# A change to a kernel

A Trainium2 kernel in raw Bass. Each change is traced through the code before it is run; then its result is given, and at the end why.

## The inputs

From the reference program:

~~~python
D_MODEL = 1024
BATCH = 1
SEQ = 256
DEPTH = 2
CHUNK = 64
N_MIXERS = 2
N_A_LAYERS = (DEPTH + 1) // 2
N_B_LAYERS = DEPTH // 2
EPS = 1e-6
RET_HEADS = 4
RET_QK_DIM = D_MODEL // RET_HEADS
RET_V_DIM = 2 * RET_QK_DIM
RET_V_WIDTH = RET_HEADS * RET_V_DIM
RET_IN_WIDTH = 2 * D_MODEL + 2 * RET_V_WIDTH
ROPE_BASE = 10000.0
SGU_BLOCK = 128
SGU_GROUPS = 8
SGU_FFN = 6 * D_MODEL
SGU_HALF = SGU_FFN // 2
SGU_GROUP_DIM = SGU_HALF // SGU_GROUPS
PEER_HEADS = 8
PEER_NKEYS = 128
PEER_EXPERTS = PEER_NKEYS * PEER_NKEYS
PEER_KEY_DIM = 256
PEER_HALF = PEER_KEY_DIM // 2
PEER_TOPK = 16
PEER_TOKEN_BLOCK = 128
DEPTH_2 = 1
MEM_LEN = 256
ATT_WIDTH = D_MODEL // 2
HEAD_DIM = 64
N_ATT_HEADS = ATT_WIDTH // HEAD_DIM
CONV_WIDTH = D_MODEL - ATT_WIDTH
CONV_K = 3
DILATED_PATTERNS = ((128, 1), (512, 4), (2048, 16))
N_MEM_HEADS = 4
MEM_HEAD_DIM = D_MODEL // N_MEM_HEADS
D_FF = 4 * D_MODEL
NORM_EPS = 1e-6
NEG_INF = -1e30
IN_COLS = 3 * ATT_WIDTH + 3 * CONV_WIDTH
def setup_inputs(seed=0):
    out = dict(first_inputs(seed))
    for name, value in second_inputs(seed + 1).items():
        if name != "x":
            out[name + "_2"] = value
    return out
def setup_inputs(seed=0):
    import zlib
    import numpy as np
    out = dict(_drawn_inputs(seed))
    spreads = {}
    factors = {'sgu_b_in': 4.619,
     'sgu_ln_g': 4.043,
     'sgu_ln_b': 7.774,
     'g_mix_2': 3.757,
     'g_attn_out_2': 8.0,
     'g_conv_out_2': 8.0,
     'g_xattn_2': 8.0,
     'g_mem_2': 8.0,
     'g_mlp_2': 4.993,
     'g_final_2': 2.736}
    for name, (base, spread) in spreads.items():
        noise = np.random.default_rng([zlib.crc32(name.encode()), seed]).standard_normal(out[name].shape)
        drawn = base * np.exp(spread * noise) if base else spread * noise
        out[name] = __import__('jax').numpy.asarray(drawn.astype(out[name].dtype))
    for name, factor in factors.items():
        out[name] = (out[name] * factor).astype(out[name].dtype)
    return out
~~~

## The kernel

This version passes the check below. Parts that the changes do not touch are left out, as marked.

~~~python
import collections
from contextlib import ExitStack
import numpy as np
import concourse.bass as bass
from concourse import mybir
F32 = mybir.dt.float32
F32R = mybir.dt.float32r
BF16 = mybir.dt.bfloat16
I32 = mybir.dt.int32
U32 = mybir.dt.uint32
ALU = mybir.AluOpType
ACT = mybir.ActivationFunctionType
AX_X = mybir.AxisListType.X
P = 128
D = 1024
S = 256
TT = S // P
KD = D // P
# ... lines 19 to 21 left out
RET_QK = D // RET_HEADS
# ... lines 23 to 83 left out
    at, before, held = [], [], {}
# ... lines 85 to 96 left out
MODS = [(0, 1), (0, 0), (1, 0), (1, 1), (0, 2), (0, 3), (0, 4), (0, 5), (1, 2), (1, 3), (1, 4), (1, 5)]
MOD = {name: v for v, name in enumerate(MODS)}
STAGED = (6 * [[("arena", 20480), ("arena", 21504), ("mod", 4), ("mod", 5)]])[2:] + 2 * [[("arena", 20480), ("arena", 21504), ("arena", 17920), ("arena", 18944)]] \
    + 2 * [[("arena", 24576), ("mod", 4), ("mod", 5)]] + [[("arena", 24576), ("mod", 5)], [("arena", 21504), ("arena", 22528), ("arena", 23552)]]
SUMMED = [0, 1, 2, 3, 4, 5, 3, 3, 4, 5]
def ada_places():
    place, before, held = [], [], {}
    for v, allowed in enumerate(STAGED):
        free = sorted(allowed, key=lambda a: held.get(a, -1))
        for k in range(KD):
            place.append(free[k % len(free)])
            before.append(held.get(place[-1]))
            held[place[-1]] = v * KD + k
    return place, before
RET_ADAS = [(0, 0)] + 3 * [(1, 1)] + 6 * [(2, 2)] + [(2, 2), (2, 1)]
# ... lines 112 to 117 stand in the diff
    out = [("ret_in", c) for c in range(11)] + [("ret_y", 0), ("ret_y", 1), ("ret_in", 11), ("ret_y", 2), ("ret_y", 3)] + [("ret_out", c) for c in range(2)]
    out += [("query", 0, c) for c in range(4)] + [("peer", 0, t) for t in range(TT)]
    out += [("sgu_v", c) for c in range(6)] + [("sgu_u", c) for c in range(6)] + [("sgu_out", c) for c in range(2)]
# ... lines 121 to 126 left out
def small_in_order():
    def turned(n):
        return [("hT", n, t, g) for t, g in (sorted(ALL, key=lambda p: p[1]) if n in BY_HALVES else ALL)]
    def mods(*vs):
        return [("mod", v, half) for v in vs for half in range(2)]
# ... lines 132 to 149 left out
def two_blocks(nc, w, out):
    MATS = matrices(w)
    blocks, first_block_of = [], {}
    for name, ap, kt, ns in MATS:
        inner = len(ns) if name == ("w_out",) else 1
        for n in ns:
            first_block_of[name + (n,)] = len(blocks) + (n if inner > 1 else ns.index(n) * (kt // BK))
        places = [(n, kb) for n in ns for kb in k_order(name, kt)]
        for n, kb in sorted(places, key=lambda place: place[1]) if inner > 1 else places:
            blocks.append(ap[n, kb].rearrange("p (k n) -> p k n", k=BK))
    SUM = sums_in_order()
    SMALL = small_in_order()
# ... lines 162 to 192 left out
    with ExitStack() as ctx:
        def sb(name, shape, dt=F32):
            return ctx.enter_context(nc.sbuf_tensor(name, shape, dt))
        def sem(name):
            return ctx.enter_context(nc.semaphore(name))
        mod_base = (nc.sbuf_base + 31) // 32 * 32
        mod = sb("mod", [P, 2, 3, D])
        ring_base = (nc.sbuf_base + 31) // 32 * 32
        ring = sb("ring", [P, R, BK, BN])
        arena_base = (nc.sbuf_base + 31) // 32 * 32
        ARENA = 25600
        arena = sb("arena", [P, ARENA])
# ... lines 205 to 216 stand in the diff
        ms = sb("ms", [P, TT])
        eps = sb("eps", [P, 2])
        root = sb("root", [P, TT])
        rstd = sb("rstd", [P, TT])
        hp = [sb("head_even", [P, 8]), sb("head_odd", [P, 8])]
        hs = hp[0]
        col = sb("col", [P, 89])
        first_cols = sb("first_cols", [P, 2, KD])
        def at(name, offset, *shape, dt=F32):
            assert offset + int(np.prod(shape)) <= ARENA, name
            return nc.alloc_sbuf_tensor_at(name, [P, *shape], dt, offset=arena_base + 4 * offset)[:]
        hT_high, hT_low = at("hT_high", 0, KD, S, dt=F32R), at("hT_low", 2048, KD, S, dt=F32R)
# ... lines 229 to 234 stand in the diff
        r_ygT = (at("r_yg_high", 4096, 16, S, dt=F32R), at("r_yg_low", 8192, 16, S, dt=F32R))
        r_v, r_h, r_g = at("r_v", 8192, TT, 2048), at("r_h", 4096, TT, D), at("r_g", 12288, TT, 2048)
# ... lines 237 to 240 left out
        early_raw = [at("early_scores", 6144, BK, BN), nc.alloc_sbuf_tensor_at("early_mod", [P, BK, BN], F32, offset=mod_base + 12288)[:]]
        early_low = [at("early_scores_low", 6144, BK, BN, dt=F32R), nc.alloc_sbuf_tensor_at("early_mod_low", [P, BK, BN], F32R, offset=mod_base + 12288)[:]]
# ... lines 243 to 246 left out
        high_rows = [nc.alloc_sbuf_tensor_at(f"uv_high{i}", [P, 2, D], F32, offset=high_base + 8192 * (2 + i))[:] for i in range(2)]
        uv_rows = arena_rows + high_rows + [spare[:]]
        p_h = nc.alloc_sbuf_tensor_at("p_h", [P, TT, D], F32, offset=gain_base)[:]
# ... lines 250 to 265 left out
        s_stats = nc.alloc_sbuf_tensor_at("s_stats", [P, TT, 6, 6], F32, offset=junk_base)[:]
        s_mean = nc.alloc_sbuf_tensor_at("s_mean", [P, TT, 2], F32, offset=junk_base + 4 * 72)[:]
        m_h = nc.alloc_sbuf_tensor_at("m_h", [P, TT, D], F32, offset=mod_base)[:]
        m_kT = nc.alloc_sbuf_tensor_at("m_kT", [P, KD, S], F32, offset=mod_base + 8192)[:]
        m_v = nc.alloc_sbuf_tensor_at("m_v", [P, TT, D], F32, offset=mod_base)[:]
        m_row_gain = nc.alloc_sbuf_tensor_at("m_row_gain", [P, D], F32, offset=mod_base + 8192)[:]
# ... lines 272 to 284 left out
        part, ss_last = ms, hp[1][:, 0:TT]
        final_gain, mix_gain, x_gain, f_gain, out_gain = gain[:, 0, :], mod[:, 1, 1, :], gain[:, 1, :], gain[:, 0, :], gain[:, 1, :]
# ... lines 287 to 294 left out
        small_ready = sem("small_ready")
# ... lines 296 to 302 left out
        c_ready, ones_ready = sem("c_ready"), sem("ones_ready")
        x_ready, root_ready, h_ready = sem("x_ready"), sem("root_ready"), sem("h_ready")
        first_in = [sem(f"first_in{k}") for k in range(KD)]
# ... lines 306 to 311 stand in the diff
        scores_ready = sem("scores_ready")
        y_sq, y_ms, y_root, yg_ready = sem("y_sq"), sem("y_ms"), sem("y_root"), sem("yg_ready")
        keys_in = sem("keys_in")
# ... lines 315 to 336 left out
            def did(ins, signal=step, value=None):
                if signal is step:
                    count[0] += 1
                    value = count[0]
                ins.then_inc(signal, 1)
                pending[signal.name] = (signal, value)
# ... lines 343 to 357 left out
        def taken_small(name):
            i = SMALL[name]
# ... lines 360 to 362 left out
        def small_of(name):
            return small[SMALL[name] % 2]
# ... lines 365 to 375 left out
        def summed(v):
            return mod[:, SUMMED[v - 2] // 3, SUMMED[v - 2] % 3, :]
# ... lines 378 to 381 left out
        for after, count in zip((25, 25, 26, 27, 28, 29), RET_LATER):
# ... lines 383 to 394 left out
        def load_ada(eng, j):
            (l, part), k, old = MODS[2 + j // KD], j % KD, ADA_BEFORE[j]
            if old is not None:
                eng.wait_ge(ada_used, old + (1 if old % KD == KD - 1 else 2))
# ... lines 399 to 404 left out
            eng.dma_start(ada_rows[ADA_AT[j]], w["ada_w"][l, k * P:(k + 1) * P, part * D:(part + 1) * D]).then_inc(ada_landed[j][0], 16)
        def mod_of(v):
            l, part = MODS[v]
# ... lines 408 to 412 left out
        def half(g):
            return slice(g * 512, (g + 1) * 512)
        def wait_mod(eng, v):
            for half in range(2):
                eng.wait_ge(*taken_small(("mod", v, half)))
# ... lines 418 to 450 left out
        def _(pool):
            def load_gain(dst, row, signal):
                pool.dma_start(dst, bc(row.rearrange("(a d) -> a d", a=1), [P, D])).then_inc(signal, 16)
            def gathers(l):
                for s in range(TT * PICKS):
# ... lines 456 to 459 left out
                    if s == OPEN_AT:
                        pool.wait_ge(small_ready, SMALL[("scores", l, 3, TT - 1)] + 1)
# ... lines 462 to 500 left out
            def load_gain_and_bias(v):
                l, part = MODS[v]
# ... lines 503 to 507 left out
                if v > 2:
                    pool.wait_ge(ada_used, KD * (v - 3) + 1)
                if v == 8:
                    pool.wait_ge(bias_zero, 2)
                pool.dma_start(bias_row[0:1, :], w["ada_b"][l:l + 1, part * D:(part + 1) * D]).then_inc(bias_in, 16)
# ... lines 513 to 539 left out
        def _(pe):
# ... lines 541 to 543 left out
            def open_small(name):
                i = SMALL[name]
                if i >= 2:
                    pe.wait_ge(small_taken[i % 2], i // 2)
            def split(i):
                if i in low_by_pool:
                    pe.wait_ge(w_low_pool, low_by_pool.index(i) + 1)
                else:
                    pe.wait_ge(w_low, low_by_dve.index(i) + 1)
# ... lines 553 to 585 left out
            def columns_product(name, mat, n, rhs, kt=KD, before=None, parts=None, during=None, tiles=range(4)):
# ... lines 587 to 590 left out
                for kb in parts:
# ... lines 592 to 595 left out
                    for nt in tiles:
                        if during and kb == parts[0]:
                            during(nt)
                        for k in range(BK):
                            kk = kb * BK + k
                            n_tile = slice(nt * P, (nt + 1) * P)
# ... lines 602 to 607 left out
            def first_columns_product():
# ... lines 609 to 611 left out
                for kb in range(2):
                    i = first_block_of[name] + kb
                    high, low = ring_high[:, high_at[i]], raw_lows[raw_at[i]]
                    for term, (a, b) in enumerate(((high, hT[0]), (high, hT[1]), (low, hT[0]))):
# ... lines 616 to 619 left out
                        for k in range(BK):
# ... lines 621 to 623 left out
                            for nt in range(4):
                                n_tile = slice(nt * P, (nt + 1) * P)
                                mm = nc.tensor.matmul(acc[:, nt // 2, nt % 2 * S:(nt % 2 + 1) * S], a[:, k, n_tile], b[:, kk, :],
                                                      start=(kk == 0 and nt % 2 == 0 and term == 0), stop=(kk == KD - 1 and term == 2),
# ... lines 628 to 633 stand in the diff
                    name = ("mod", v, half)
                    open_small(name)
                    nc.tensor.matmul(small_of(name)[:, :], ones[:], rows[:, half * 512:(half + 1) * 512],
                                     start=True, stop=True).then_inc(small_ready, 1)
            def sum_first_columns(v):
                pe.wait_ge(first_used, KD + v)
                name = ("first_mod", v)
                open_small(name)
                for f in range(KD):
                    mm = nc.tensor.matmul(small_of(name)[:, f:f + 1], first_rows[KD - 1][:, 1 - v, f * P:(f + 1) * P], ones[:, 0:1],
                                          start=True, stop=True)
                mm.then_inc(small_ready, 1)
            def keep_running(name, count):
                open_small(name)
                for _ in range(count):
                    nc.tensor.matmul(small_of(name)[:, :].rearrange("p (a b) -> p a b", b=P), ident[:],
                                     ones[:].unsqueeze(1).broadcast_to([P, 4, P]), start=True, stop=True)
            def keep_warm(name, count):
                open_sum(name)
                for _ in range(count):
                    nc.tensor.matmul(sum_of(name)[:, 0, :].rearrange("p (a b) -> p a b", b=P), ident[:],
                                     ones[:].unsqueeze(1).broadcast_to([P, 4, P]), start=True, stop=True)
            def turn_group(n, h, t, g):
                pe.wait_ge(h_ready, h_count(n, t, g))
                name = ("hT", n, t, g)
                open_small(name)
                for k in range(4):
                    mm = nc.tensor.transpose(small_of(name)[:, k * P:(k + 1) * P],
                                             h[:, t, (4 * g + k) * P:(4 * g + k + 1) * P], ident[:])
                mm.then_inc(small_ready, 1)
# ... lines 664 to 693 left out
            def retention():
# ... lines 695 to 697 left out
                def attend(h):
# ... lines 699 to 702 left out
                    open_small(name)
                    sc = small_of(name)
                    for jt in range(TT):
                        o = sc[:, 0:S] if jt == 0 else sc[:, S:S + P]
                        for half in range(2):
                            mm = nc.tensor.matmul(o, r_kT[:, 2 * h + half, jt * P:(jt + 1) * P],
                                                  r_qT[:, 2 * h + half, jt * P:S], start=(half == 0), stop=(half == 1))
                    mm.then_inc(small_ready, 1)
# ... lines 711 to 721 left out
                def turn_head(h):
                    pe.wait_ge(yg_ready, h + 1)
                    for b in (2 * h, 2 * h + 1):
                        name = ("ygT", b)
                        open_small(name)
                        for q in range(4):
                            t, f = q % 2, 2 * b + q // 2
                            mm = nc.tensor.transpose(small_of(name)[:, q * P:(q + 1) * P], r_g[:, t, f * P:(f + 1) * P], ident[:])
                        mm.then_inc(small_ready, 1)
# ... lines 731 to 754 left out
            def peer(l):
# ... lines 756 to 797 left out
                def scores(c):
                    pe.wait_ge(keys_in, 16 * (l + 1))
                    pe.wait_ge(*taken_sum(("query", l, c)))
                    for t in range(TT):
# ... lines 802 to 806 left out
                        mm.then_inc(small_ready, 1)
# ... lines 808 to 825 left out
                for t in range(TT):
                    open_small(("scores", l, 0, t))
                    head_scores(small_of(("scores", l, 0, t)), t, (0, 1) if t else (1,)).then_inc(small_ready, 1)
                columns_product(("query", l, 1), ("query", l), 1, hT, parts=(0,), tiles=(1, 2, 3))
                columns_product(("query", l, 1), ("query", l), 1, hT, parts=(1,))
                def between(s):
                    if s in PIECES:
                        piece = PIECES.index(s) + 8
# ... lines 834 to 838 left out
                    if s == TAKE_AT[3] + 4:
                        sum_mod(7 + 4 * l)
                    if l == 0 and s in SUM_AT:
                        if SUM_AT[s] == 3:
                            pe.wait_ge(mod_gain_used, 1)
                        sum_mod(SUM_AT[s])
                    if l == 1 and s in MEM_AT:
                        turn_rows(6, m_h, (MEM_AT.index(s),))
# ... lines 847 to 850 left out
                    if s in TILE_AT:
                        if l == 1:
                            pe.wait_ge(kv_taken, 4)
                        step = TILE_AT.index(s)
# ... lines 855 to 861 left out
                for i in range(UNITS):
# ... lines 863 to 867 left out
                    for k in range(h * TOPK, (h + 1) * TOPK):
# ... lines 869 to 875 left out
                        for half in range(2):
                            mm = nc.tensor.matmul(acc[:, half, :], p_diag[:, n % DIAGS, :], v[:, half * 512:(half + 1) * 512],
                                                  start=(k == 0), stop=(k == PICKS - 1))
                            if s == TT * PICKS - 1 and half == 0:
# ... lines 880 to 884 left out
            def memory_block(c, kb):
# ... lines 886 to 892 left out
                for k in range(BK):
                    kk = kb * BK + k
                    if c < 2:
                        for nt in range(4):
                            n_tile = slice(nt * P, (nt + 1) * P)
# ... lines 898 to 908 left out
            def sgu():
                turn_rows(2, p_h, (1,))
# ... lines 911 to 917 stand in the diff
                    for q in range(2):
                        f = 2 * b + q
                        for t in range(TT):
                            mm = nc.tensor.matmul(small_of(name)[:, q * S + t * P:q * S + (t + 1) * P],
                                                  s_v[:, t, f * P:(f + 1) * P], s_wsT[:, f // (CU // GROUPS), :],
                                                  start=True, stop=True)
                    mm.then_inc(small_ready, 1)
                def mix_next(kb):
                    for b in (2 * kb + 2, 2 * kb + 3):
                        if b < CU // 2:
# ... lines 928 to 936 stand in the diff
                        mix(1)
                    columns_product(("sgu_u", c), ("sgu_u",), c, hT)
                rows_product(("sgu_out", 0), ("sgu_out",), 0, s_us, CU, mix_next)
                rows_product(("sgu_out", 1), ("sgu_out",), 1, s_us, CU, lambda kb: sum_mod(10) if kb == 2 else None, apart=2)
            def softmax_turned(tag, h, blocks_of):
                name = (tag + "T", h)
                open_small(name)
                for q, src in enumerate(blocks_of):
                    mm = nc.tensor.transpose(small_of(name)[:, q * P:(q + 1) * P], src, ident[:])
                mm.then_inc(small_ready, 1)
            def hybrid():
# ... lines 948 to 963 left out
                def att_out(b):
# ... lines 965 to 967 left out
                    open_small(name)
                    for j in range(2):
                        h, pT = 2 * b + j, b_pT[b % 2][:, j, :]
                        o = [small_of(name)[:, (2 * t + j) * HD:(2 * t + j + 1) * HD] for t in range(TT)]
# ... lines 972 to 975 left out
                    mm.then_inc(small_ready, 1)
# ... lines 977 to 1000 left out
                for t in range(TT):
                    pe.wait_ge(arow_ready, t + 1)
                    name = ("att_rows", t)
                    open_small(name)
                    for q in range(4):
                        mm = nc.tensor.transpose(small_of(name)[:, q * P:(q + 1) * P], b_att[:, t, q * P:(q + 1) * P], ident[:])
                    mm.then_inc(small_ready, 1)
# ... lines 1008 to 1011 left out
                for c in range(2):
                    open_sum(("w_out", c))
                    for t in range(TT):
                        if c == 0 and t == 1:
                            pe.wait_ge(sq_ready, 1)
                            open_small(("conv_sq",))
                            for q in range(4):
                                mm = nc.tensor.matmul(small_of(("conv_sq",))[:, 0:S], ones[:], b_sq[:, q, :], start=(q == 0), stop=(q == 3))
                            mm.then_inc(small_ready, 1)
# ... lines 1021 to 1030 left out
            def memory():
# ... lines 1032 to 1043 left out
                def attend(h):
                    pe.wait_ge(*taken_small(("mattT", h)))
                    name = ("matto", h)
                    open_small(name)
                    for e in range(2):
                        for m in range(2):
                            mm = nc.tensor.matmul(small_of(name)[:, e * S:(e + 1) * S],
                                                  m_v[:, m, h * S + e * P:h * S + (e + 1) * P], n_pT[:, h % 2, m, :],
                                                  start=(m == 0), stop=(m == 1))
                    mm.then_inc(small_ready, 1)
# ... lines 1054 to 1081 left out
                rows_product(("o_mem", 1), ("o_mem",), 1, n_oT, KD, first_half)
            def mlp():
                for c in range(8):
# ... lines 1085 to 1091 stand in the diff
            sum_first_columns(0)
            sum_first_columns(1)
            retention()
# ... lines 1095 to 1101 left out
        def _(dve):
# ... lines 1103 to 1106 left out
            def lows(upto):
                while split_blocks[0] <= upto:
                    i = split_blocks[0]
                    if i not in low_by_pool:
                        dve.wait_ge(w_high, i + 1)
                        did(V.tensor_tensor(raw_lows[raw_at[i]], raws[raw_at[i]], ring_high[:, high_at[i]].bitcast(F32), ALU.subtract),
                            w_low, low_by_dve.index(i) + 1)
                    split_blocks[0] += 1
            lowered = [0]
            def low_of(dst, high, full, name=None, signal=(dve_step, None)):
                lowered[0] += 1
                dve.wait_ge(t_high, lowered[0])
                did(V.tensor_tensor(dst, full, high.bitcast(F32), ALU.subtract), *(taken_small(name) if name else signal))
            def lows_hT(n, groups=ALL):
                for t, g in groups:
                    name = ("hT", n, t, g)
                    place = (slice(None), slice(4 * g, 4 * g + 4), slice(t * P, (t + 1) * P))
                    low_of(hT_low[place], hT_high[place], small_of(name)[:, :].rearrange("p (k t) -> p k t", t=P), name)
            ada_done, scaled = [0], [0]
# ... lines 1126 to 1131 stand in the diff
                        dve.wait_ge(bias_in, 16 * (v - 1))
                    if j:
                        dve.wait_ge(ada_used, j)
                    if k == KD - 1 and v > 7:
                        dve.wait_ge(small_ready, SMALL[("mod", v - 1, 1)] + 1)
                    did(V.scalar_tensor_tensor(out=summed(v) if k == KD - 1 else rows, in0=rows, scalar=col[:, k:k + 1], in1=ada_rows[ADA_AT[j - 1]] if k else bias_row,
                                               op0=ALU.mult, op1=ALU.add), ada_used, j + 1)
# ... lines 1139 to 1150 left out
            def scale_row(v):
                scaled[0] += 1
                dve.wait_ge(mod_gain_in, 16 * scaled[0])
                for half in range(2):
                    name, part = ("mod", v, half), slice(half * 512, (half + 1) * 512)
                    dve.wait_ge(small_ready, SMALL[name] + 1)
                    did(V.scalar_tensor_tensor(out=mod_of(v)[:, part], in0=small_of(name)[:, :], scalar=1.0, in1=mod_gain[:, part],
# ... lines 1158 to 1160 left out
            def norm(n, src, dst, scale, shift=None, shift_mod=None, begun=False):
# ... lines 1162 to 1176 left out
                for t, g in ALL:
                    if n == 6:
                        ins = V.scalar_tensor_tensor(out=dst[:, t, half(g)], in0=src[:, t, half(g)], scalar=rstd[:, t:t + 1], in1=scale[:, half(g)],
                                                     op0=ALU.mult, op1=ALU.mult)
                    else:
                        ins = V.scalar_tensor_tensor(out=dst[:, t, half(g)], in0=dst[:, t, half(g)], scalar=rstd[:, t:t + 1], in1=shift[:, half(g)],
                                                     op0=ALU.mult, op1=ALU.add)
                    did(ins, h_ready, h_count(n, t, g))
            def finish_tile(n, t, h, shift):
# ... lines 1186 to 1188 left out
                for g in range(2):
                    did(V.scalar_tensor_tensor(out=h[:, t, half(g)], in0=h[:, t, half(g)], scalar=rstd[:, t:t + 1], in1=shift[:, half(g)],
# ... lines 1191 to 1214 left out
            def product_by_halves(n, name, g, scale):
                dve.wait_ge(sum_ready, SUM[name] + 1)
                for t in range(TT):
                    xc = x[:, t, half(g)]
# ... lines 1219 to 1222 left out
                    did(V.tensor_tensor(b_h[:, t, half(g)], xc, scale[:, half(g)], ALU.mult), h_ready, h_count(n, t, g))
# ... lines 1224 to 1238 left out
            def first_modulations():
# ... lines 1240 to 1261 left out
                for v in range(2):
                    name = ("first_mod", v)
                    dve.wait_ge(small_ready, SMALL[name] + 1)
# ... lines 1265 to 1315 left out
            def retention():
                def decayed(h):
                    name = ("ret_s", h)
                    dve.wait_ge(small_ready, SMALL[name] + 1)
# ... lines 1320 to 1598 left out
            def sgu():
# ... lines 1600 to 1617 left out
                def mixed(b):
                    name = ("mixed", b)
                    dve.wait_ge(small_ready, SMALL[name] + 1)
# ... lines 1621 to 1678 left out
            def hybrid():
                def att_max(b):
                    name, stat = ("att", b), b_stat[:, b % 2]
                    dve.wait_ge(sum_ready, SUM[name] + 1)
                    for t in range(TT):
                        part, keys = slice(t * P, t * P + (t + 1) * P), (t + 1) * P
# ... lines 1685 to 1696 left out
                def att_take(b):
                    name, split_heads = ("atto", b), dict(t=TT, j=2)
                    dve.wait_ge(small_ready, SMALL[name] + 1)
# ... lines 1700 to 1751 left out
                dve.wait_ge(small_ready, SMALL[name] + 1)
# ... lines 1753 to 1771 left out
            def memory():
# ... lines 1773 to 1796 left out
                for h in range(0, MEM_HEADS, 2):
# ... lines 1798 to 1805 left out
                    for g in (h, h + 1):
                        name = ("matto", g)
                        low_of(n_oT[1][:, 2 * g:2 * g + 2, :].rearrange("p e t -> p (e t)"),
                               n_oT[0][:, 2 * g:2 * g + 2, :].rearrange("p e t -> p (e t)"), small_of(name)[:, :], name)
# ... lines 1810 to 1817 left out
            def mlp():
# ... lines 1819 to 1831 left out
                def add_scaled(c, t):
                    name, xc = ("down", c), x[:, t, half(c)]
# ... lines 1834 to 1843 left out
                for t in range(TT):
                    one = slice(t, t + 1)
# ... lines 1846 to 1850 left out
                    dve.wait_ge(root_ready, norm_count(9, t))
                    did(V.reciprocal(ss[:, one], root[:, one]))
                    settle()
# ... lines 1854 to 1860 stand in the diff
            retention()
            peer(0)
# ... lines 1863 to 1868 left out
        def _(act):
# ... lines 1870 to 1872 left out
            def highs(upto):
                while split_blocks[0] <= upto:
# ... lines 1875 to 1878 left out
                    did(A.activation(ring_high[:, high_at[i]], raws[raw_at[i]], ACT.Copy), w_high, i + 1)
                    split_blocks[0] += 1
            raised = [0]
            def high_of(dst, full):
                raised[0] += 1
                did(A.activation(dst, full, ACT.Copy), t_high, raised[0])
# ... lines 1885 to 1897 left out
            def first_half_root(n):
# ... lines 1899 to 1902 left out
                did(A.activation(part[:], ss[:], ACT.Identity, scale=1.0 / D, bias=eps[:, 0:1]))
                settle()
            def last_half_root(n, t):
                one = slice(t, t + 1)
                act.wait_ge(x_ready, norm_count(n, t))
                square(x[:, t, 512:D], ss_last[:, one])
                did(A.activation(root[:, one], ss_last[:, one], ACT.Sqrt, scale=1.0 / D, bias=part[:, one]), root_ready, norm_count(n, t))
            def tile_root(n, t):
                one = slice(t, t + 1)
# ... lines 1912 to 1915 left out
            def last_tile_root(l):
                n, one = (5 if l else 2), slice(1, 2)
# ... lines 1918 to 1920 left out
                did(A.activation(part[:, one], ss[:, one], ACT.Identity, scale=1.0 / D, bias=eps[:, 0:1]))
# ... lines 1922 to 1924 left out
            def final_tile_square(t):
                one = slice(t, t + 1)
                act.wait_ge(final_rows, t + 1)
                did(A.activation(junk[:], b_h[:, t, :], ACT.Square, accum_out=ss_last[:, one]), final_sq, t + 1)
            def final_tile_root(t):
                one = slice(t, t + 1)
# ... lines 1931 to 1933 left out
            def take_hT(n, groups=ALL):
                for t, g in groups:
                    name = ("hT", n, t, g)
                    act.wait_ge(small_ready, SMALL[name] + 1)
                    high_of(hT_high[:, 4 * g:4 * g + 4, t * P:(t + 1) * P],
                            small_of(name)[:, :].rearrange("p (k t) -> p k t", t=P))
            def take_first_tile(n):
                for g in range(2):
                    name = ("hT", n, 0, g)
                    take_small(name, p_hT[:, 4 * g:4 * g + 4, :], small_of(name)[:, :].rearrange("p (k t) -> p k t", t=P))
            def take_small(name, dst, src):
                act.wait_ge(small_ready, SMALL[name] + 1)
                did(A.activation(dst, src, ACT.Copy), *taken_small(name))
            def take_sum(name, dst, func=ACT.Copy):
                act.wait_ge(sum_ready, SUM[name] + 1)
# ... lines 1949 to 1954 stand in the diff
                    take_small(name, mod_of(v)[:, half * 512:(half + 1) * 512], small_of(name)[:, :])
            def retention():
# ... lines 1957 to 1966 left out
                def yg_high(h):
                    for b in (2 * h, 2 * h + 1):
                        act.wait_ge(small_ready, SMALL[("ygT", b)] + 1)
                        high_of(r_ygT[0][:, 2 * b:2 * b + 2, :].rearrange("p f t -> p (f t)"), small_of(("ygT", b))[:, :])
# ... lines 1971 to 1984 left out
                for c in range(4):
                    if c == 3:
                        root_table()
                        head_root(0)
                        head_root(1)
# ... lines 1990 to 1996 stand in the diff
                head_root(3)
                yg_high(1)
                highs(first + 2)
# ... lines 2000 to 2005 stand in the diff
                first_half_root(1)
                load_keys(0)
# ... lines 2008 to 2013 left out
            def peer(l):
# ... lines 2015 to 2020 left out
                def take_scores(c):
                    for t in range(TT):
                        name = ("scores", l, c, t)
                        heads = slice(0 if c or t else S, 512)
                        take_small(name, p_s[:, c, t, heads], small_of(name)[:, heads])
                first = query_first[l]
                act.wait_ge(head_ready, l + 1)
                did(A.activation(p_qT[:, 0, 0:2, 0:P], sum_of(("query", l, 1))[:, 0, 0:S].rearrange("p (a t) -> p a t", t=P), ACT.Copy), head_taken, l + 1)
# ... lines 2029 to 2031 left out
                did(A.activation(p_s[:, 0, 0, 0:S], sum_of(("query", l, 1))[:, 1, 0:S], ACT.Copy), first_copied, l + 1)
                highs(first + 3)
                act.wait_ge(query_head, l + 1)
                did(A.activation(p_qT[:, 0, 0:2, :].rearrange("p a t -> p (a t)"), sum_of(("query", l, 0))[:, 0, :], ACT.Copy))
                act.wait_ge(sum_ready, SUM[("query", l, 0)] + 1)
                did(A.activation(p_qT[:, 0, 2:4, :].rearrange("p a t -> p (a t)"), sum_of(("query", l, 0))[:, 1, :], ACT.Copy),
# ... lines 2038 to 2042 left out
                for i in range(UNITS):
                    if l == 1 and i - KV_UNIT in (2, 4, 6, 8):
# ... lines 2045 to 2047 left out
                        did(A.activation(dst, pair[kv_pair][:, :, :], ACT.Copy), kv_taken, c + 1)
                    for k in range(TOPK):
# ... lines 2050 to 2057 left out
                        did(A.activation(p_w[:, d:d + 1], p_act[:, d:d + 1], ACT.Copy, scale=p_gate[:, s % PICKS:s % PICKS + 1]))
# ... lines 2059 to 2061 left out
                        did(A.activation(p_diag[:, n % DIAGS, :], ident[:], ACT.Copy, scale=p_w[:, d:d + 1]), diag_ready, n + 1)
# ... lines 2063 to 2073 left out
                        if s == TAKE_AT[3] + 6:
                            take_mod(7 + 4 * l)
                        if l == 0 and s - 2 in SUM_AT:
                            take_mod(SUM_AT[s - 2])
                        if l == 1 and k == 10 and KV_UNIT <= i < KV_UNIT + 8:
                            highs(kv_first + i - KV_UNIT + 2)
                        if l == 1 and s - 2 in MEM_AT:
                            t = MEM_AT.index(s - 2)
# ... lines 2082 to 2092 left out
                    final_tile_square(1)
                    final_tile_root(1)
                take_hT(2 if l == 0 else 5, ((1, 0), (1, 1)))
# ... lines 2096 to 2117 stand in the diff
                    for q in range(4):
                        f = 4 * c + q
                        did(A.activation(s_u[:, f, :], sum_of(name)[:, q // 2, q % 2 * S:(q % 2 + 1) * S], ACT.Gelu_apprx_tanh,
# ... lines 2121 to 2139 left out
            def hybrid():
# ... lines 2141 to 2148 left out
                def take_turned(b):
                    for j in range(2):
                        name = ("attT", 2 * b + j)
                        take_small(name, b_pT[b % 2][:, j, :], small_of(name)[:, 0:384])
# ... lines 2153 to 2170 left out
                for tap, dst in ((1, b_sq), (2, b_tap)):
                    for q in range(4):
                        did(A.activation(dst[:, q, :], b_uT[:, q, tap:tap + S], ACT.Copy,
# ... lines 2174 to 2184 left out
                for t in range(TT):
                    act.wait_ge(small_ready, SMALL[("att_rows", t)] + 1)
                    high_of(b_mT[0][:, 0:4, t * P:(t + 1) * P], small_of(("att_rows", t))[:, :].rearrange("p (k t) -> p k t", t=P))
# ... lines 2188 to 2194 left out
            def memory():
# ... lines 2196 to 2205 left out
                def turned_and_out(h):
                    for g in (h, h + 1):
                        take_small(("mattT", g), n_pT[:, g % 2, :, :].rearrange("p m t -> p (m t)"), small_of(("mattT", g))[:, :])
                    for g in (h, h + 1):
                        act.wait_ge(small_ready, SMALL[("matto", g)] + 1)
                        high_of(n_oT[0][:, 2 * g:2 * g + 2, :].rearrange("p e t -> p (e t)"), small_of(("matto", g))[:, :])
# ... lines 2212 to 2244 left out
                highs(block_after(("down",), 1))
                for t in range(TT):
                    last_half_root(9, t)
# ... lines 2248 to 2253 stand in the diff
                square(x[:, t, :], ss[:, t:t + 1])
            did(A.activation(root[:], ss[:], ACT.Sqrt, scale=1.0 / D, bias=eps[:, 0:1]), root_ready, 1)
            settle()
# ... lines 2257 to 2259 left out
            for t, g in ALL:
                did(A.activation(r_h[:, t, half(g)], x[:, t, half(g)], ACT.Copy, scale=rstd[:, t:t + 1]), h_ready, h_count(0, t, g))
            for t, g in ALL:
                name = ("hT", 0, t, g)
                take_small(name, r_xT[:, 4 * g:4 * g + 4, t * P:(t + 1) * P], small_of(name)[:, :].rearrange("p (k t) -> p k t", t=P))
# ... lines 2265 to 2279 left out
def shape_constants():
# ... lines 2281 to 2294 left out
    half = RET_QK // 2
    inv_freq = (1.0 / (f(ROPE_BASE) ** (np.arange(half, dtype=f) / f(half)))).astype(f)
# ... lines 2297 to 2331 left out
~~~

## The check

Each version is built for the chip and then run in the instruction-level simulator with its race detector on. The run must end, and the outputs must be finite and agree with the reference within bounds. A version can fail by a data race, a semaphore race, a deadlock, NaN or inf, wrong values, a read of memory that it has not written, or a refusal by the build. The simulator fills memory that was never written with NaN and refuses most reads of bytes that still belong to an earlier tile. The race detector takes semaphore waits and drains, with what follows from them, as order. Queue order serves between TensorE's matmuls and transposes, except in the row-tile case below; on another engine it does not order a compute instruction's write after an earlier compute instruction's read, whatever the distance. It also counts as data races, when nothing orders them, two engines on one PSUM bank and 32-partition quadrant, reads included; two matmuls from different row tiles of one tiling mode into one bank and quadrant; and two Pool instructions in which different Q7 cores both read or both write the same 16 partitions, the cores being counted from each operand's start partition. A wait on an engine's compute instruction covers its earlier compute instructions. Most reads of SBUF or PSUM bytes last written under another tensor's name are refused, padding included.

## Change 1, to the kernel above

~~~diff
--- before.py
+++ after.py
@@ -112,6 +112,8 @@
 RET_LATER = (1, 1, 2, 2, 2, 3)
 SUM_AT = {66: 2, 74: 3}
 FILL = {2: 4, 5: 7}
+SPLIT_SUMS = (4, 5, 6, 8, 9)
+LOW_LATER = 3
 def numbered(names):
     return {name: i for i, name in enumerate(names)}
 def sums_in_order():
@@ -205,12 +207,14 @@
         ring_low = nc.alloc_sbuf_tensor_at("ring_low", [P, R, BK, BN], F32R, offset=ring_base)
         high_base = (nc.sbuf_base + 31) // 32 * 32
         ring_high = sb("ring_high", [P, RH, BK, BN], F32R)
+        spare_base = (nc.sbuf_base + 31) // 32 * 32
         spare = sb("spare", [P, 2, D])
         x = sb("x", [P, TT, D])
         gain_base = (nc.sbuf_base + 31) // 32 * 32
         gain = sb("gain", [P, 2, D])
         ident = sb("ident", [P, P])
-        ones = sb("ones", [P, P])
+        ones_round = sb("ones", [P, P], F32R)
+        ones = ones_round[:].bitcast(F32)
         junk_base = (nc.sbuf_base + 31) // 32 * 32
         junk = sb("junk", [P, D], BF16)
         ss = sb("ss", [P, TT])
@@ -229,6 +233,8 @@
         hT = (hT_high, hT_low)
         first_rows = [at(f"first{k}", (8192 + 2048 * k) if k < 7 else 2048, 2, D) for k in range(KD)]
         ada_rows = {a: mod[:, a[1] // 3, a[1] % 3, :] if a[0] == "mod" else at(f"ada{a[1]}", a[1], D) for a in sorted(set(ADA_AT))}
+        mod_low = nc.alloc_sbuf_tensor_at("mod_low", [P, 2, 3, D], F32R, offset=mod_base)
+        row_high = nc.alloc_sbuf_tensor_at("row_high", [P, 2, D], F32R, offset=spare_base)
         mod_gain, bias_row = gain[:, 0, :], gain[:, 1, :]
         r_xT, r_full = at("r_xT", 6144, KD, S), at("r_full", 4096, KD, S)
         r_qT, r_kT = at("r_qT", 4096, KD, S), at("r_kT", 6144, KD, S)
@@ -306,6 +312,7 @@
         first_used, rstd_ready, first_cols_ready, first_low = sem("first_used"), sem("rstd_ready"), sem("first_cols_ready"), sem("first_low")
         ada_in = {a: sem(f"ada_in_{a[0]}{a[1]}") for a in ada_rows}
         ada_used, bias_zero = sem("ada_used"), sem("bias_zero")
+        row_high_ready, row_low_ready, ones_rounded = sem("row_high_ready"), sem("row_low_ready"), sem("ones_rounded")
         mod_gain_in, mod_gain_used = sem("mod_gain_in"), sem("mod_gain_used")
         kv_ready, kv_taken, mem_gain_in = sem("kv_ready"), sem("kv_taken"), sem("mem_gain_in")
         rope_ang, rope_raw, rope_ready = sem("rope_ang"), sem("rope_raw"), sem("rope_ready")
@@ -628,6 +635,18 @@
                                                       skip_group_check=True)
                     mm.then_inc(sum_ready if kb else w_used, 1)
             def sum_mod(v):
+                if v in SPLIT_SUMS:
+                    n = SPLIT_SUMS.index(v)
+                    place = SUMMED[v - 2]
+                    pe.wait_ge(row_high_ready, n + 1)
+                    pe.wait_ge(row_low_ready, n + 1)
+                    for half in range(2):
+                        name, part = ("mod", v, half), slice(half * 512, (half + 1) * 512)
+                        open_small(name)
+                        nc.tensor.matmul(small_of(name)[:, :], ones_round[:], row_high[:, n % 2, part], start=True, stop=False)
+                        nc.tensor.matmul(small_of(name)[:, :], ones_round[:], mod_low[:, place // 3, place % 3, part],
+                                         start=False, stop=True).then_inc(small_ready, 1)
+                    return
                 pe.wait_ge(ada_used, (v - 1) * KD)
                 rows = summed(v)
                 for half in range(2):
@@ -911,7 +930,6 @@
                 second_tile(2, ("sgu_v", 0), ("sgu_v",), 6)
                 for c in range(1, 6):
                     rows_product(("sgu_v", c), ("sgu_v",), 6 + c, hT, KD)
-                sum_mod(8)
                 def mix(b):
                     name = ("mixed", b)
                     open_small(name)
@@ -928,9 +946,10 @@
                             mix(b)
                     pe.wait_ge(us_done, 2 * kb + 2)
                 for c in range(6):
-                    if c == 3:
+                    if c == 1:
+                        sum_mod(8)
+                    if c == 5:
                         sum_mod(9)
-                    if c == 5:
                         pe.wait_ge(v_ready, TT)
                         pe.wait_ge(ws_zero, 1)
                         mix(0)
@@ -1085,7 +1104,7 @@
                     columns_product(("up", c), ("up",), c, hT, before=parts_of_hT(8), during=None if c else turn_late(8, b_h))
                 for c in range(2):
                     rows_product(("down", c), ("down",), c, f_a, 32, lambda kb: pe.wait_ge(a_low, kb + 1), apart=2 * c)
-            pe.wait_ge(ones_ready, 2)
+            pe.wait_ge(ones_rounded, 1)
             pe.wait_ge(cst_in, 16)
             turn_rows(0, r_h)
             keep_running(("first_mod", 0), 4)
@@ -1126,6 +1145,11 @@
             def adas(count):
                 for j in range(ada_done[0], ada_done[0] + count):
                     v, k = 2 + j // KD, j % KD
+                    if k == LOW_LATER and v - 1 in SPLIT_SUMS:
+                        n, place = SPLIT_SUMS.index(v - 1), SUMMED[v - 3]
+                        dve.wait_ge(row_high_ready, n + 1)
+                        did(V.tensor_tensor(mod_low[:, place // 3, place % 3, :], mod[:, place // 3, place % 3, :], row_high[:, n % 2, :].bitcast(F32), ALU.subtract),
+                            row_low_ready, n + 1)
                     rows = ada_rows[ADA_AT[j]]
                     dve.wait_ge(*ada_landed[j])
                     if k == 0:
@@ -1854,7 +1878,7 @@
                     did(V.tensor_scalar(f_out[:, t, :], f_out[:, t, :], ss[:, one], None, ALU.mult))
                     settle()
                     dve.sem_inc(out_ready, 1)
-            did(V.memset(ones[:], 1.0), ones_ready, 1)
+            did(V.memset(spare[:, 0, 0:P], 1.0), ones_ready, 1)
             did(V.memset(eps[:], EPS), ones_ready, 2)
             did(V.memset(bias_row, 0.0), bias_zero, 1)
             first_modulations()
@@ -1949,6 +1973,12 @@
                 did(A.activation(dst, sum_of(name)[:, :, :], func), *taken_sum(name))
             def columns(t):
                 return t.rearrange("p (a b) t -> p a (b t)", b=2)
+            def row_split(v):
+                n, place = SPLIT_SUMS.index(v), SUMMED[v - 2]
+                if n >= 2:
+                    act.wait_ge(small_ready, SMALL[("mod", SPLIT_SUMS[n - 2], 1)] + 1)
+                act.wait_ge(ada_used, (v - 1) * KD)
+                did(A.activation(row_high[:, n % 2, :], mod[:, place // 3, place % 3, :], ACT.Copy), row_high_ready, n + 1)
             def take_mod(v):
                 for half in range(2):
                     name = ("mod", v, half)
@@ -1990,7 +2020,11 @@
                         take_mod(4)
                         highs(first)
                         yg_high(0)
+                    if c == 1:
+                        row_split(4)
                     highs(block_after(("ret_in",), 8 + c))
+                    if c == 2:
+                        row_split(5)
                     take_sum(("ret_in", 8 + c), r_g[:, :, c * 512:(c + 1) * 512], ACT.Silu)
                 root_table()
                 head_root(2)
@@ -2000,6 +2034,7 @@
                 yg_high(2)
                 highs(first + 3)
                 yg_high(3)
+                row_split(6)
                 highs(first + 4)
                 take_mod(5)
                 highs(query_first[0] + 1)
@@ -2096,22 +2131,26 @@
                 act.wait_ge(uv_used, TT * PICKS * (l + 1))
             def sgu():
                 for c in range(6):
+                    if c == 5:
+                        row_split(8)
                     highs(block_after(("sgu_v",), 6 + c))
                     act.wait_ge(v_raw, c + 1)
                     vc = s_v[:, :, c * BN:(c + 1) * BN]
                     did(A.activation(vc, vc, ACT.Gelu_apprx_tanh), v_gelu, c + 1)
-                take_mod(8)
                 def us_high(b):
                     act.wait_ge(us_ready, b + 1)
                     high_of(s_us[0][:, 2 * b:2 * b + 2, :], s_t[:, 4 + 2 * (b % 2):6 + 2 * (b % 2), :])
                 for c in range(6):
                     name = ("sgu_u", c)
                     if c == 5:
+                        take_mod(9)
                         for b in range(2):
                             us_high(b)
                     highs(block_after(("sgu_u",), c) - (c == 5))
-                    if c == 3:
-                        take_mod(9)
+                    if c == 1:
+                        take_mod(8)
+                    if c == 2:
+                        row_split(9)
                     act.wait_ge(sum_ready, SUM[name] + 1)
                     if c == 3:
                         act.wait_ge(v_gained, TT)
@@ -2248,6 +2287,7 @@
             act.wait_ge(c_in, 16)
             act.wait_ge(ones_ready, 2)
             did(A.activation(col[:, 0:KD], col[:, 0:KD], ACT.Silu), c_ready, 1)
+            did(A.activation(ones_round[:], spare[:, 0, 0:P], ACT.Copy), ones_rounded, 1)
             root_table()
             act.wait_ge(x_in, 16)
             for t in range(TT):
~~~

### Trace

1. Hunks in order.
   - Constants: `SPLIT_SUMS = (4, 5, 6, 8, 9)` and `LOW_LATER = 3`.
   - Allocation: `spare_base`; `ones` becomes a bitcast view of the F32R tensor `ones_round`, with the same bytes.
   - Aliases: `mod_low` over `mod`, and `row_high` over `spare`.
   - Semaphores: `row_high_ready`, `row_low_ready`, `ones_rounded`.
   - PE `sum_mod`: two F32R matmuls per half for split sums. `sum_mod(8)` moves to sgu_u c=1 and `sum_mod(9)` to c=5. The first PE wait becomes `ones_rounded`.
   - DVE `adas`: a subtraction into `mod_low` at k=3 of the next modulation. The memset of ones goes to `spare[:, 0, 0:P]`.
   - ACT: `row_split` for 4, 5, 6, 8, 9; `take_mod(8)` and `take_mod(9)` move; a Copy writes `ones_round`.

2. Space and shapes. `row_high` is [P, 2, D] at 4 bytes, 8192 bytes, equal to `spare`. `mod_low` is [P, 2, 3, D], equal to `mod`. `ones_round` keeps 512 bytes. SBUF does not grow. Each matmul output is [P, 512] fp32, 2 KiB, one bank.

3. Who writes ones before the first read? DVE memsets `spare`, and `ones_ready` reaches 1, then 2 with eps. ACT has `act.wait_ge(ones_ready, 2)`, then copies to `ones_round`, giving `ones_rounded` 1. PE waits for that before any matmul. The view carries the same tensor's name, so fp32 readers see bytes written under "ones". `ones[:]`, `ones[:, 0:1]` and `.unsqueeze(1)` are ordinary slices of an access pattern. Any reader of ones on DVE or Pool would stand in left-out lines; none is printed.

4. Indices of the split. `row_split(v)` and `sum_mod(v)` use SUMMED[v-2]; the DVE uses SUMMED[v-3] with its own v one higher. v=4 gives place 2, 5 gives 3, 6 gives 4, 8 gives 3, 9 gives 3. The lows fall at j = 27, 35, 43, 59, 67 with n = 0 to 4. `row_high` slots are 0, 1, 0, 1, 0. All three engines agree.

5. One sum by hand, v=4. DVE j=23 writes `summed(4)` and `ada_used` becomes 24. ACT waits for (4-1)*8 = 24, reads `mod`, writes `row_high` slot 0, and `row_high_ready` becomes 1. DVE at j=27 waits for 1, then writes `mod_low` over the same bytes. PE waits for both semaphores. Could DVE overwrite `mod` while ACT reads it? The wait on `row_high_ready` closes that. Both names PE reads were written under those names. The low's in0 is `mod`, last written under `mod`.

6. Reuse of a slot. `row_split(6)` waits for ("mod", 4, 1). PE waited for row_low 1 before those matmuls, so the DVE read of slot 0 and the PE reads are both over. `row_split(8)` waits for mod 5 and `row_split(9)` for mod 6, likewise. ACT's own read of `spare` for ones comes before its write to slot 0 in `row_split(4)`; queue order is not enough, but `settle()` stands after that Copy.

7. `spare` is also the last of `uv_rows`. Do peer(0)'s gathers meet `row_high`? v=6 is part (0, 4), an FFN modulation of layer 0 that the norm before peer(0) needs, so its PE sum precedes the scores and picks that gathers depend on. The exact lines are left out. After peer(0), `act.wait_ge(uv_used, TT * PICKS * (l + 1))` orders the gathers' readers before `row_split(8)`. Peer(1)'s gathers come after sgu and its scores.

8. Take-back into `mod`. `take_mod` half 0 may write while PE still computes half 1, but the halves read disjoint columns. ACT's read in `row_split` lies behind the same PE chain. v=9 writes place 3, where mod_low of 8 lies: at k=7 DVE waits for SMALL[("mod", 8, 1)] + 1, which closes it. For v=10 at place 4 the wait is on mod 9.

9. Retention, deadlock question. Cumulative RET_ADAS by chunk: 0, 2, 4, 6, 10, 14, 18, 22, 26, 30, 34, 37. Count 24 is reached in chunk 8, and j=27 is in chunk 9's first pair. ACT issues `row_split(4)` at c=1, chunk 9, before that chunk's highs. Count 32 comes with chunk 10's first pair; `row_split(5)` stands at c=2 after the highs of chunk 10, so DVE's lows are not starved. j=35 is in chunk 11. `take_mod(4)` is at c=3, after both splits. These counts fit, though the DVE loop itself is left out.

10. Retention tail. RET_LATER gives 38, 39, 41, 43, 45, 48. `row_split(6)` needs 40, in the third group, and the low j=43 is in the fifth. ACT stands after `yg_high(3)` and before `highs(first + 4)`. A cycle would need DVE to want block first+4 before its third group, or to run its fifth group before head 3's yg. The load list ties group three to block 26 and group five to block 28, which agrees with the placement. By its end 48 are done, so v=6's low lies inside retention. The DVE lines are left out.

11. Sgu. From 48, the sums need 72 before `sum_mod(10)` over twelve chunks, about two each. 56 would come around sgu_v chunk 3, and `row_split(8)` stands at c=5. j=59 would come around sgu_v 5, and `sum_mod(8)` stands at sgu_u c=1. j=63 needs mod 8's matmuls, issued at c=1 before the product; both halves can use the two small slots without `take_mod(8)` first. `row_split(9)` at c=2 needs 64. j=67 would come around c=3, and `sum_mod(9)` is at c=5. The real per-chunk counts are left out, but the moves match this rate.

12. SMALL order. It was mod 8, mod 9, mixed 0 on PE; with `sum_mod(8)` at c=1 and `sum_mod(9)` at c=5 before `mix(0)`, it is unchanged. `mix(0)` needs mod 9's half 0 taken, and ACT runs `take_mod(9)` at c=5 before `us_high`, so no cycle with `us_ready`.

13. Accumulation and legality. start=True, then start=False into the same small slot, consecutive on PE: the Trainium skill (PSUM page) states that the first clears the bits and the second adds. Only the second signals, and PE matmuls complete in order. Operands are both F32R, produced by ACT Copy or DVE subtraction with F32R output, as with `ring_high` and `ring_low`. The DVE subtraction has both inputs in SBUF from partition 0.

14. Values. High plus residue times 1.0 summed over partitions keeps near-fp32 accuracy; 1.0 is exact in F32R.

15. Weighing. No printed line shows a fault. The riskiest access is DVE's in-place `mod_low` write, closed by `dve.wait_ge(row_high_ready, n + 1)`. The remaining doubt is a cycle through left-out `adas` calls, or an unseen user of `spare` or `ones`. The forecast is a pass.

Verdict before the run: it passes the check (chance of passing: 77 in 100).

### Result

The version passed the check.

## Why change 1 passed

A near version read memory that it had not written, or went out of bounds:

~~~text
RuntimeError: Attempt to read data for sbuf tensor ones (id: 15) accessed memory that's potentially conflicting with
  - ones_round_50 (line 218, 
~~~

From that version to this one:

~~~diff
--- before.py
+++ after.py
@@ -214,7 +214,6 @@
         gain = sb("gain", [P, 2, D])
         ident = sb("ident", [P, P])
-        ones_base = (nc.sbuf_base + 31) // 32 * 32
-        ones = sb("ones", [P, P])
-        ones_round = nc.alloc_sbuf_tensor_at("ones_round", [P, P], F32R, offset=ones_base)
+        ones_round = sb("ones", [P, P], F32R)
+        ones = ones_round[:].bitcast(F32)
         junk_base = (nc.sbuf_base + 31) // 32 * 32
         junk = sb("junk", [P, D], BF16)
@@ -1880,5 +1879,5 @@
                     settle()
                     dve.sem_inc(out_ready, 1)
-            did(V.memset(ones[:], 1.0), ones_ready, 1)
+            did(V.memset(spare[:, 0, 0:P], 1.0), ones_ready, 1)
             did(V.memset(eps[:], EPS), ones_ready, 2)
             did(V.memset(bias_row, 0.0), bias_zero, 1)
@@ -2289,5 +2288,5 @@
             act.wait_ge(ones_ready, 2)
             did(A.activation(col[:, 0:KD], col[:, 0:KD], ACT.Silu), c_ready, 1)
-            did(A.activation(ones_round[:], ones[:], ACT.Copy), ones_rounded, 1)
+            did(A.activation(ones_round[:], spare[:, 0, 0:P], ACT.Copy), ones_rounded, 1)
             root_table()
             act.wait_ge(x_in, 16)
~~~

The easiest break was the `ones` buffer. It now has fp32 readers through `ones` (for example `sum_first_columns`) and F32R readers through `ones_round` in `sum_mod`.

The rule that decides is in the check's text: most reads of SBUF or PSUM bytes last written under another tensor's name are refused.

Here `ones = ones_round[:].bitcast(F32)` is a view of one tensor, so `did(A.activation(ones_round[:], spare[:, 0, 0:P], ACT.Copy), ones_rounded, 1)` writes for both kinds of reader. The seed sits in `spare`, and `pe.wait_ge(ones_rounded, 1)` orders the first PE read.

The near version placed a second tensor, `ones_round`, at `ones_base` over `ones`, and copied `ones[:]` into it. Later reads under `ones` met bytes last written as `ones_round`. The message names exactly this pair, but not the reading instruction; a PE matmul on `ones[:]` is likely.

The values would have been 1.0 under either name, so that refusal concerns the checker's bookkeeping; harmlessness on a chip was not run.

The other aliases hold in part by printed lines. DVE's `mod_low` write waits for `row_high_ready`, and PE waits for both parts before reading. Slot reuse waits for the matmuls of `SPLIT_SUMS[n - 2]`.

The trace in hindsight. The forecast was right. Step 3 decided it: "The view carries the same tensor's name". Steps 5, 6 and 8 close the `mod_low` and `row_high` reuse, and their counts 24, 27 and the n-2 slot waits recount correctly. Step 15 ranked the `mod_low` write as riskiest, whereas the near failure lay in `ones`.

Steps 7, 9, 10 and 11 rested partly on left-out lines: the PE position of v=6's sum, the DVE loops and the sgu rate of about two per chunk. Step 6 also relied on the unprinted body of `settle()`. The pass settles the deadlock and unseen-user doubts for the simulator only. Staged ada loads into `("mod", 4)` after `mod_low` of v=6 were not traced.

To carry over. When a buffer gains a rounded F32R form for some readers, check that every reader uses a view of the one tensor that the last write names, not a second tensor allocated over the same bytes.
